# A change to a kernel

A Trainium2 kernel in Tile for eight cores. Each change is traced through the code before it is run; then its result is given, and at the end why.

## The inputs

From the reference program:

~~~python
D_MODEL = 2048
BATCH = 1
SEQ = 512
DEPTH = 1
HEAD_DIM = 128
D_MIX = D_MODEL
D_CONV = D_MIX // 4
D_FOX = (3 * D_MIX) // 8
D_NSA = D_MIX - D_CONV - D_FOX
H_FOX = D_FOX // HEAD_DIM
H_NSA = D_NSA // HEAD_DIM
NSA_KV_HEADS = 2
NSA_GROUP = H_NSA // NSA_KV_HEADS
NSA_KV_DIM = NSA_KV_HEADS * HEAD_DIM
CONV_WIDTH = 3
Q_BLOCK = 128
CMP_LEN = 32
CMP_STRIDE = 16
CMP_HIDDEN = 256
SEL_LEN = 64
SEL_TOPK = 16
WINDOW = 512
REL_BUCKETS = 32
REL_MAX_DIST = 128
NORM_EPS = 1e-6
NEG_BIG = -1e30
FORCED_SCORE = 1e4
N_IN = 4 * D_CONV + 4 * D_FOX + H_FOX + 2 * D_NSA + 6 * NSA_KV_DIM + 3 * H_NSA
kernel_name = "hybrid_conv_fox_nsa_trunk"
_drawn_inputs = setup_float32
def setup_float32(seed: int = 0) -> dict:
    key = jax.random.key(0)
    ks = jax.random.split(key, 18)
    f32 = jnp.float32
    def nrm(k, shape, sc):
        return jax.random.normal(k, shape, f32) * sc
    flat_cmp = CMP_LEN * HEAD_DIM
    return {
        'x': nrm(ks[0], (BATCH, SEQ, D_MODEL), 1.0),
        'c': nrm(ks[1], (BATCH, D_MODEL), 1.0),
        'w_ada': nrm(ks[2], (DEPTH, D_MODEL, 3 * D_MODEL), 0.5 * D_MODEL ** -0.5),
        'b_ada': nrm(ks[3], (DEPTH, 3 * D_MODEL), 0.02),
        'pre_norm': 1.0 + nrm(ks[4], (DEPTH, D_MODEL), 0.05),
        'post_norm': 1.0 + nrm(ks[5], (DEPTH, D_MODEL), 0.05),
        'w_in': nrm(ks[6], (DEPTH, D_MODEL, N_IN), D_MODEL ** -0.5),
        'b_forget': jax.random.uniform(ks[7], (DEPTH, H_FOX), f32, 1.0, 4.0),
        'conv_w': nrm(ks[8], (DEPTH, CONV_WIDTH, D_CONV), CONV_WIDTH ** -0.5),
        'cmp_pe_k': nrm(ks[9], (DEPTH, CMP_LEN, HEAD_DIM), 0.5),
        'cmp_w1_k': nrm(ks[10], (DEPTH, flat_cmp, CMP_HIDDEN), flat_cmp ** -0.5),
        'cmp_w2_k': nrm(ks[11], (DEPTH, CMP_HIDDEN, HEAD_DIM), 2.0 * CMP_HIDDEN ** -0.5),
        'cmp_pe_v': nrm(ks[12], (DEPTH, CMP_LEN, HEAD_DIM), 0.5),
        'cmp_w1_v': nrm(ks[13], (DEPTH, flat_cmp, CMP_HIDDEN), flat_cmp ** -0.5),
        'cmp_w2_v': nrm(ks[14], (DEPTH, CMP_HIDDEN, HEAD_DIM), 2.0 * CMP_HIDDEN ** -0.5),
        'w_out': nrm(ks[15], (DEPTH, D_MIX, D_MODEL), D_MIX ** -0.5),
        'rel_bias': nrm(ks[16], (REL_BUCKETS, H_NSA), 0.5),
    }
def setup_float32(seed=0):
    import zlib
    import numpy as np
    out = dict(_drawn_inputs(seed))
    spreads = {}
    factors = {'post_norm': 3.658, 'cmp_pe_k': 3.112}
    for name, (base, spread) in spreads.items():
        noise = np.random.default_rng([zlib.crc32(name.encode()), seed]).standard_normal(out[name].shape)
        drawn = base * np.exp(spread * noise) if base else spread * noise
        out[name] = __import__('jax').numpy.asarray(drawn.astype(out[name].dtype))
    for name, factor in factors.items():
        out[name] = (out[name] * factor).astype(out[name].dtype)
    return out
def setup_inputs():
    return {k: jnp.asarray(v).astype(jnp.bfloat16) for k, v in setup_float32(0).items()}
~~~

## The kernel

This version passes the check below.

~~~python
import math
import numpy as np
import concourse.bass as bass
from concourse import mybir
F32 = mybir.dt.float32
BF = mybir.dt.bfloat16
AF = mybir.ActivationFunctionType
OP = mybir.AluOpType
AX = mybir.AxisListType
GROUP = [list(range(8))]
NEG = -1.0e30
SCALE = 128 ** -0.5
def input_shard_spec():
    c8 = ("core_a", "core_b", "hbm")
    return {
        "w_out": (None, None, c8),
        "cmp_w1_k": (None, None, ("core_b", "hbm")),
        "cmp_w1_v": (None, None, ("core_b", "hbm")),
    }
def _bucket(n):
    n = np.maximum(n, 0)
    nf = np.maximum(n, 16).astype(np.float32)
    large = 16 + (np.log(nf / np.float32(16)).astype(np.float32) / np.float32(math.log(8.0))
                  * np.float32(16)).astype(np.int32)
    return np.where(n < 16, n, np.minimum(large, 31))
def _tables():
    import ml_dtypes
    bf = ml_dtypes.bfloat16
    m = np.arange(1024)
    dist = 511 - m
    onehot = np.zeros((33, 1024), np.float32)
    b = np.where(dist >= 0, _bucket(dist), 32)
    onehot[b, m] = 1.0
    rev = np.eye(32)[::-1]
    def put(blocks):
        t = np.zeros((128, 128))
        for src, dst in blocks:
            t[32 * src:32 * src + 32, 32 * dst:32 * dst + 32] = rev
        return t
    t0 = put([(3, j) for j in range(4)])
    t1 = put([(3, 0), (3, 1)])
    for j in range(4):
        for base in (0, 32, 64):
            t0[base + j, 32 * j:32 * j + 32] = 1.0
            if j < 2:
                t1[base + 4 + j, 32 * j:32 * j + 32] = 1.0
    t2 = put([(0, 0), (0, 1), (1, 2), (1, 3)])
    t3 = put([(2, 0), (2, 1), (3, 2), (3, 3)])
    ty0 = put([(0, 2), (0, 3)])
    ty5 = put([(1, 0), (1, 1)])
    cx = put([(j, j) for j in range(4)])
    cy = put([(0, 0), (1, 1)])
    tabs = np.concatenate([t0, t1, t2, t3, ty0, ty5, cx, cy], axis=1)
    isv = np.array([[0, 0, 0], [0, 0, 0], [1, 1, 1], [1, 1, 1],
                    [0, 0, 0], [0, 0, 0], [1, 1, 0], [0, 1, 1]], np.float32)
    rows = np.arange(64)
    percore = np.zeros((8, 128, 7), np.float32)
    for r in range(8):
        q = np.where(rows < 32, 32 * r + rows, 256 + 32 * r + rows - 32)
        percore[r, 0:64, 3] = q >= 31
    percore[:, :, 0:3] = isv[:, None, :]
    percore[:, :, 4:7] = 1.0 - isv[:, None, :]
    return onehot.astype(bf), np.eye(128).astype(bf), tabs.astype(bf), percore
def kernel(tc, ins, outs):
    nc = tc.nc
    out = outs[0]
    x = ins["x"][0]
    w_in = ins["w_in"][0]
    w_ada = ins["w_ada"][0]
    onehot_d, ident_d, tabs_d, percore_d = [nc.inline_tensor(t, name=f"tab{i}") for i, t in enumerate(_tables())]
    def after(inst, other):
        tc.add_manual_dep(inst.ins, other.ins.name,
                          mybir.DependencyInfo(mybir.DependencyClass.Sync, mybir.DependencyReason.DATA),
                          reason="dma order")
        return inst
    with (
        tc.sbuf_pool(name="const", bufs=1) as cp,
        tc.psum_pool(name="psum", bufs=1) as pp,
        tc.sbuf_pool(name="work", bufs=2) as wp,
        tc.manual_schedule(),
    ):
        def ct(shape, dt, name, tag=None):
            return cp.tile(shape, dt, name=name, tag=tag or name)
        def mm(shape, dt, name):
            return pp.tile(shape, dt, name=name, tag="mm", bufs=3)
        def ps(shape, dt, name):
            return pp.tile(shape, dt, name=name, tag="s", bufs=3)
        def pt(shape, dt, name):
            return pp.tile(shape, dt, name=name, tag="pt", bufs=2)
        modall = ct([128, 8, 4], F32, "modall")
        xnT = ct([128, 16, 8, 64], BF, "xnT")
        wfg = ct([128, 8, 48], BF, "wfg")
        kvall = ct([128, 8, 3, 512], BF, "kvall")
        fall = ct([6, 2, 8, 32], F32, "fall")
        hidall = ct([64, 8, 62], BF, "hidall")
        qz = ct([128, 8, 192], BF, "qz")
        cv = ct([128, 8, 136], BF, "cv")
        yall = [ct([128, 16, 8, 32], BF, f"yall{i}") for i in range(2)]
        ssall = [ct([128, 9, 2], F32, f"ssall{i}") for i in range(2)]
        fin = [ct([128, 2, 8, 256], BF, f"fin{i}") for i in range(2)]
        dests = [modall, xnT, wfg, kvall, fall, hidall, qz, cv, *yall, *ssall, *fin]
        w_v = w_in.rearrange("(k p) c -> p k c", p=128)
        wada_v = w_ada.rearrange("(k p) (s c) -> p k s c", p=128, s=3)
        with tc.collective(replica_groups=GROUP, shared_outs=[d[:] for d in dests], sems=28) as cc:
            sems = iter(cc.sems)
            def send(dst, src, pat, rearr=False):
                s = next(sems)
                kw = {"rearrange": pat} if rearr else {"repeat": pat}
                inc = cc.remote_dma_broadcast_einops(dst, src, remote_sem=s, **kw)
                cc.wait_inc(s, inc, acquire=[dst])
            ident = ct([128, 128], BF, "ident")
            nc.scalar.dma_start(out=ident[:], in_=ident_d[:, :])
            c16 = ct([16, 128], BF, "c16")
            nc.scalar.dma_start(out=c16[:], in_=ins["c"][0].rearrange("(k p) -> k p", p=128))
            rel = ct([33, 7], BF, "rel")
            nc.vector.memset(rel[:], 0.0)
            nc.vector.memset(rel[32:33, :], NEG)
            nc.scalar.dma_start(out=rel[0:32, 0:6], in_=ins["rel_bias"][:, :])
            pid = nc.partition_id()
            xo = ct([64, 2048], BF, "xo", "t3")
            nc.sync.dma_start(out=xo[:], in_=x[bass.ds(pid * 64, 64), :])
            wada = ct([128, 16, 2, 256], BF, "wada", "big")
            wkv = ct([128, 16, 384], BF, "wkv", "t5")
            off_kv = pid * 384 + 2816 + (pid // 4) * 1542
            cuts = [0, 2, 6, 11, 16]
            def load_ada(q, s):
                nc.sync.dma_start(out=wada[:, 8 * q:8 * q + 8, s, :],
                                  in_=wada_v[:, 8 * q:8 * q + 8, s, bass.ds(pid * 256, 256)])
            def load_kv(q):
                k0, k1 = cuts[q], cuts[q + 1]
                return nc.sync.dma_start(out=wkv[:, k0:k1, :], in_=w_v[:, k0:k1, bass.ds(off_kv, 384)])
            small = ct([18, 128], BF, "small")
            load_ada(0, 0)
            for s in range(2):
                nc.sync.dma_start(out=small[2 * s:2 * s + 2, :],
                                  in_=ins["b_ada"][0, 2048 * s:2048 * s + 2048].rearrange("(r p) -> r p", p=128)[bass.ds(pid * 2, 2), :])
            load_ada(0, 1)
            nc.sync.dma_start(out=small[4:6, :], in_=ins["pre_norm"][0].rearrange("(r p) -> r p", p=128)[bass.ds(pid * 2, 2), :])
            nc.sync.dma_start(out=small[6:18, :], in_=ins["conv_w"][0].rearrange("j (k p) -> (j k) p", p=128))
            load_ada(1, 0)
            onehot = ct([33, 800], BF, "onehot")
            nc.sync.dma_start(out=onehot[:], in_=onehot_d[:, bass.ds(224 - pid * 32, 800)])
            load_ada(1, 1)
            load_kv(0)
            load_kv(1)
            warm = ct([1, 8], F32, "warm")
            nc.vector.memset(warm[:], 0.0)
            nc.scalar.activation(warm[:], warm[:], AF.Tanh)
            th = ct([16, 128], F32, "th")
            nc.scalar.activation(th[:], c16[:], AF.Tanh, scale=0.5)
            cs = ct([16, 128], BF, "cs")
            nc.vector.scalar_tensor_tensor(cs[:], th[:], 1.0, c16[:], OP.add, OP.mult)
            neghalf = ct([128, 4], F32, "neghalf")
            nc.gpsimd.memset(neghalf[:], -0.5)
            sq = ct([64, 2048], BF, "sq", "t2")
            ss = ct([64, 2], F32, "ss")
            nc.scalar.activation(sq[:, 0:1024], xo[:, 0:1024], AF.Square, accum_out=ss[:, 0:1])
            nc.vector.scalar_tensor_tensor(sq[:, 1024:2048], xo[:, 1024:2048], 1.0, xo[:, 1024:2048], OP.mult, OP.mult, accum_out=ss[:, 1:2])
            ms = ct([64, 1], F32, "ms")
            nc.vector.tensor_tensor(ms[:], ss[:, 0:1], ss[:, 1:2], OP.add)
            nc.vector.tensor_scalar(ms[:], ms[:], 1.0 / 2048, 1e-6, OP.mult, OP.add)
            rs = ct([64, 1], F32, "rs")
            nc.gpsimd.tensor_tensor(rs[:], ms[:], neghalf[0:64, 0:1], OP.pow)
            pct = pt([128, 16], BF, "pct")
            nc.tensor.transpose(pct[:], cs[:], ident[0:16, 0:16])
            cT = ct([128, 16], BF, "cT")
            nc.vector.tensor_scalar(cT[:], pct[:], 0.5, None, OP.mult)
            xn = ct([64, 2048], BF, "xn", "t4")
            xoT = ct([128, 16, 64], BF, "xoT")
            pxt = ps([128, 16, 64], BF, "pxt")
            for q in range(2):
                nc.vector.tensor_scalar(xn[:, 1024 * q:1024 * q + 1024], xo[:, 1024 * q:1024 * q + 1024], rs[:], None, OP.mult)
                for k in range(8 * q, 8 * q + 8):
                    nc.tensor.transpose(pxt[:, k, :], xn[:, k * 128:(k + 1) * 128], ident[0:64, 0:64])
            nc.scalar.copy(xoT[:, 0:8], pxt[:, 0:8])
            nc.scalar.copy(xoT[:, 8:16], pxt[:, 8:16])
            def send_x(q):
                k0, k1 = cuts[q], cuts[q + 1]
                send(xnT[:, k0:k1], xoT[:, k0:k1], "R p t f -> S p t R f")
            send_x(0)
            psm = pt([128, 18], BF, "psm")
            nc.tensor.transpose(psm[:], small[:], ident[0:18, 0:18])
            sc = ct([128, 18], F32, "sc")
            nc.vector.tensor_copy(sc[:], psm[:])
            cw = sc[:, 6:18].rearrange("p (j k) -> p j k", j=3)
            pmod = pt([128, 4], F32, "pmod")
            for q in range(2):
                for s in range(2):
                    for k in range(8 * q, 8 * q + 8):
                        for hf in range(2):
                            nc.tensor.matmul(pmod[:, 2 * s + hf:2 * s + hf + 1], wada[:, k, s, hf * 128:hf * 128 + 128], cT[:, k:k + 1],
                                             start=k == 0 and s == 0 and hf == 0, stop=k == 15, skip_group_check=True)
            mod = ct([128, 4], F32, "mod")
            nc.vector.tensor_tensor(mod[:], pmod[:], sc[:, 0:4], OP.add)
            mod_i = nc.vector.scalar_tensor_tensor(mod[:, 2:4], mod[:, 2:4], 1.0, sc[:, 4:6], OP.add, OP.mult)
            send(modall[:], mod[:], "R p f -> S p R f")
            send_x(1)
            send_x(2)
            vb = ct([7, 800], BF, "vb")
            for hf in range(2):
                pv = ps([7, 400], F32, "pv")
                nc.tensor.matmul(pv[:], rel[:], onehot[:, hf * 400:(hf + 1) * 400], start=True, stop=True)
                nc.scalar.copy(vb[:, hf * 400:(hf + 1) * 400], pv[:])
            vd = nc.dram_tensor("vd", [7, 800], BF)
            after(load_kv(2), mod_i)
            load_kv(3)
            wfgo = ct([128, 2, 24], BF, "wfgo")
            wr = w_in.rearrange("(r j p) c -> r p j c", r=8, p=128)
            nc.sync.dma_start(out=wfgo[:, :, 0:6], in_=wr[bass.ds(pid, 1), :, :, 4352:4358].rearrange("o p j c -> (o p) j c"))
            nc.sync.dma_start(out=wfgo[:, :, 6:24], in_=wr[bass.ds(pid, 1), :, :, 7430:7448].rearrange("o p j c -> (o p) j c"))
            nc.sync.dma_start(out=vd[:, :], in_=vb[:])
            percore = ct([128, 7], F32, "percore")
            nc.sync.dma_start(out=percore[:], in_=percore_d[bass.ds(pid, 1), :, :].rearrange("o p c -> (o p) c"))
            wqz = ct([128, 16, 384], BF, "wqz")
            off_qz = pid * 384 + 2048 + ((pid + 2) // 4) * 1542 + ((pid + 2) // 8) * 12
            for q in range(2):
                nc.sync.dma_start(out=wqz[:, 8 * q:8 * q + 8, :], in_=w_v[:, 8 * q:8 * q + 8, bass.ds(off_qz, 384)])
            FX = ct([128, 768], BF, "FX")
            bx = ct([128, 2, 512], BF, "bx")
            by = ct([64, 2, 512], BF, "by")
            for a in range(2):
                o = 256 * (1 - a)
                nc.sync.dma_start(out=bx[:, a], in_=bass.AP(vd, 800 + o, [[800, 4], [1, 32], [1, 512]]))
                nc.sync.dma_start(out=by[:, a], in_=bass.AP(vd, o, [[4000, 2], [1, 32], [1, 512]]))
            nc.sync.dma_start(out=FX[96:128, 0:512], in_=bass.AP(vd, 800 * 6, [[1, 32], [1, 512]]))
            nc.sync.dma_start(out=FX[96:128, 512:768], in_=bass.AP(vd, 800 * 6 + 256, [[1, 32], [1, 256]]))
            bf6 = ct([6, 1], BF, "bf6")
            nc.sync.dma_start(out=bf6[:], in_=ins["b_forget"].rearrange("o h -> h o"))
            tabs = ct([128, 8, 128], BF, "tabs")
            nc.sync.dma_start(out=tabs[:].rearrange("p a f -> p (a f)"), in_=tabs_d[:, :])
            wco = ct([128, 2, 16, 256], BF, "wco", "big")
            wcv = wco[:, 0]
            wo = wco[:, 1]
            nc.sync.dma_start(out=wcv, in_=w_v[:, :, bass.ds(pid * 256, 256)])
            pe = ct([64, 128], BF, "pe")
            nc.sync.dma_start(out=pe[0:32, :], in_=ins["cmp_pe_k"][0])
            nc.sync.dma_start(out=pe[32:64, :], in_=ins["cmp_pe_v"][0])
            w1 = ct([128, 32, 64], BF, "w1", "t1")
            w2 = ct([64, 2, 4, 128], BF, "w2")
            nc.sync.dma_start(out=w2[:, 0], in_=ins["cmp_w2_k"][0].rearrange("(r h) d -> h r d", h=64))
            nc.sync.dma_start(out=w2[:, 1], in_=ins["cmp_w2_v"][0].rearrange("(r h) d -> h r d", h=64))
            cvs = ct([128, 8, 2, 2, 34], BF, "cvs")
            nc.gpsimd.memset(cvs[:, 0, :, 0, 0:2], 0.0)
            ones = ct([1, 128], BF, "ones")
            nc.gpsimd.memset(ones[:], 1.0)
            nc.gpsimd.memset(FX[0:96, :], 0.0)
            zero6 = ct([6, 512], F32, "zero6")
            nc.gpsimd.memset(zero6[:], 0.0)
            G = ct([128, 2, 5], F32, "G")
            nc.gpsimd.memset(G[:], 1.0)
            for i in range(2):
                nc.gpsimd.memset(ssall[i][:, 8], 1e-6)
            Gc = ct([128, 2, 2], F32, "Gc")
            nc.gpsimd.memset(Gc[:], 0.0)
            kcv = ct([128, 3, 512], BF, "kcv")
            nc.gpsimd.memset(kcv[:, 2, 32:512], 0.0)
            o32 = ct([128, 128], F32, "o32")
            nc.gpsimd.memset(o32[:], 1.0 / 32)
            hT = xnT[:].rearrange("p k r f -> p k (r f)")
            kvs = ct([128, 3, 512], BF, "kvs", "t4")
            pk = [mm([128, 512], F32, f"pk{t}") for t in range(3)]
            def kv_mm(k, t):
                nc.tensor.matmul(pk[t][:], wkv[:, k, t * 128:(t + 1) * 128], hT[:, k], start=k == 0, stop=k == 15)
            for k in range(16):
                r, hf = divmod(k, 2)
                shift, scale = modall[:, r, hf:hf + 1], modall[:, r, 2 + hf:3 + hf]
                if k % 4 == 3:
                    nc.scalar.activation(hT[:, k], hT[:, k], AF.Identity, bias=shift, scale=scale)
                else:
                    nc.vector.tensor_scalar(hT[:, k], hT[:, k], scale, shift, OP.mult, OP.add)
                if k == 2:
                    pace = ct([128, 1], BF, "pace")
                    nc.gpsimd.tensor_copy(pace[:], hT[:, 2, 0:1])
                    send_x(3)
                    send(wfg[:], wfgo[:].rearrange("p j c -> p (j c)"), "R p f -> S p R f")
                if k < 12:
                    for t in range(3):
                        kv_mm(k, t)
            for t in range(3):
                for k in range(12, 16):
                    kv_mm(k, t)
            how = ct([128, 16, 2, 32], BF, "how", "t2")
            for a in range(2):
                nc.gpsimd.tensor_copy(how[:, :, a], hT[:, :, bass.ds(256 * a + pid * 32, 32)])
            kts = [wp.tile([128, 512], BF, name="kt", tag="kt", bufs=3) for _ in range(3)]
            nc.scalar.copy(kts[0][:], pk[0][:])
            nc.vector.tensor_copy(kts[1][:], pk[1][:])
            nc.scalar.copy(kts[2][:], pk[2][:])
            wfgk = wfg[:].rearrange("p r (j c) -> p (r j) c", j=2)
            pf = pt([6, 64], F32, "pf")
            for k in range(16):
                nc.tensor.matmul(pf[:], wfgk[:, k, 0:6], how[:, k].rearrange("p a f -> p (a f)"), start=k == 0, stop=k == 15)
            fz = ct([6, 64], F32, "fz")
            nc.vector.tensor_scalar(fz[:], pf[:], bf6[:], None, OP.add)
            fa = ct([6, 64], F32, "fa")
            nc.scalar.activation(fa[:], fz[:], AF.Abs)
            fe = ct([6, 64], F32, "fe")
            nc.scalar.activation(fe[:], fa[:], AF.Exp, scale=-1.0)
            pg = pt([64, 18], F32, "pg")
            for k in range(16):
                nc.tensor.matmul(pg[:], how[:, k].rearrange("p a f -> p (a f)"), wfgk[:, k, 6:24], start=k == 0, stop=k == 15)
            gt = ct([64, 18], F32, "gt")
            nc.scalar.activation(gt[:], pg[:], AF.Tanh, scale=0.5)
            fl = ct([6, 64], F32, "fl")
            nc.scalar.activation(fl[:], fe[:], AF.Ln, bias=1.0)
            nc.scalar.activation(warm[:], warm[:], AF.Tanh)
            qzs = ct([128, 8, 3, 2, 32], BF, "qzs", "t3")
            def kv_form(t):
                pn_ = pt([128, 512], BF, "pnat")
                for b in range(4):
                    nc.tensor.transpose(pn_[:, b * 128:(b + 1) * 128], kts[t][:, b * 128:(b + 1) * 128], ident[:])
                nc.vector.tensor_scalar(kts[t][:], kts[t][:], percore[:, 4 + t:5 + t], None, OP.mult)
                return nc.vector.scalar_tensor_tensor(kvs[:, t], pn_[:], percore[:, t:t + 1], kts[t][:], OP.mult, OP.add)
            def kv_send(t):
                send(kvall[:, :, t], kvs[:, t], "R p f -> S p R f")
            def qz_mm(pq, t, ks):
                for k in ks:
                    nc.tensor.matmul(pq[:], wqz[:, k, t * 128:(t + 1) * 128], hT[:, k], start=k == 0, stop=k == 15)
            def qz_evac(pq, t):
                v = pq[:].rearrange("p (a s f) -> p s a f", a=2, s=8)
                nc.scalar.copy(qzs[:, 0:4, t], v[:, 0:4])
                return nc.vector.tensor_copy(qzs[:, 4:8, t], v[:, 4:8])
            xc = ct([128, 4, 256], BF, "xc")
            pn = ct([128, 256], BF, "pn")
            bgr = ct([1, 256], BF, "bgr")
            wadag = ct([128, 16, 256], BF, "wadag", "t5")
            pq = ps([128, 512], F32, "pq")
            qz_mm(pq, 0, range(0, 2))
            kv_form(0)
            kv_send(0)
            gs = ct([64, 18], F32, "gs")
            nc.vector.tensor_scalar(gs[:], gt[:], 0.5, 0.5, OP.mult, OP.add)
            gso = ct([64, 18], F32, "gso")
            nc.vector.tensor_scalar(gso[:], gs[:], percore[0:64, 3:4], None, OP.mult)
            fm = ct([6, 64], F32, "fm")
            nc.vector.tensor_scalar(fm[:], fz[:], 0.0, None, OP.min)
            fs = ct([6, 2, 32], F32, "fs")
            nc.vector.tensor_tensor(fs[:].rearrange("p a f -> p (a f)"), fl[:], fm[:], OP.subtract)
            send(fall[:], fs[:], "R p t f -> S p t R f")
            qz_mm(pq, 0, range(2, 8))
            kv_form(1)
            kv_send(1)
            qz_mm(pq, 0, range(8, 12))
            ppe = pt([128, 64], BF, "ppe")
            nc.tensor.transpose(ppe[:], pe[:], ident[0:64, 0:64])
            kv_form(2)
            kv_send(2)
            qz_mm(pq, 0, range(12, 16))
            qz_evac(pq, 0)
            nc.vector.tensor_copy(kcv[:, 2, 0:32], ppe[:, bass.ds((pid // 4) * 32, 32)])
            kv = kvall[:].rearrange("p r t f -> p (r t) f")
            for a in range(2):
                rows = slice(32 * a, 32 * a + 32)
                for j, (m0, c0) in enumerate([(2, 4), (2, 5), (1, 1), (1, 2)]):
                    nc.gpsimd.tensor_copy(G[32 * j:32 * j + 32, a, m0:m0 + 3], gs[rows, c0:c0 + 13:6])
                    nc.gpsimd.tensor_copy(Gc[32 * j:32 * j + 32, a, 0:1], gso[rows, 3 + 3 * j:4 + 3 * j])
                for j in range(2):
                    nc.gpsimd.tensor_copy(Gc[32 * j:32 * j + 32, a, 1:2], gso[rows, 15 * j:15 * j + 1])
            pq = ps([128, 512], F32, "pq")
            qz_mm(pq, 1, range(16))
            cum = ct([6, 512], F32, "cum")
            nc.vector.tensor_tensor_scan(cum[:], fall[:].rearrange("p a r f -> p (a r f)"), zero6[:], 0.0, OP.add, OP.add)
            r1 = ct([6, 512], F32, "r1")
            nc.vector.tensor_copy(FX[0:6, 0:512], cum[:])
            nc.vector.tensor_tensor(r1[:], cum[:], FX[0:6, 0:512], OP.subtract)
            nc.vector.tensor_copy(FX[32:38, 0:512], r1[:])
            nc.vector.tensor_tensor(r1[:], r1[:], FX[32:38, 0:512], OP.subtract)
            nc.vector.tensor_copy(FX[64:70, 0:512], r1[:])
            nc.vector.tensor_copy(FX[0:96, 512:768], FX[0:96, 0:256])
            qz_evac(pq, 1)
            pq = ps([128, 512], F32, "pq")
            qz_mm(pq, 2, range(16))
            nc.vector.tensor_copy(kcv[:, 0:2], kv[:, bass.ds(12 + (pid // 4) * 2, 2), :])
            qz_i = qz_evac(pq, 2)
            send(qz[:], qzs[:].rearrange("p s t a f -> p s (t a f)"), "R p S f -> S p R f", rearr=True)
            qzv = qz[:].rearrange("p r (t f) -> p (r t) f", t=3)
            after(nc.sync.dma_start(out=w1[:], in_=ins["cmp_w1_k"][0].rearrange("(l d) h -> d l h", d=128), cond=pid < 4), qz_i)
            nc.sync.dma_start(out=w1[:], in_=ins["cmp_w1_v"][0].rearrange("(l d) h -> d l h", d=128), cond=pid >= 4)
            nc.sync.dma_start(out=wadag[:], in_=wada_v[:, :, 2, bass.ds(pid * 256, 256)])
            nc.sync.dma_start(out=bgr[:], in_=ins["b_ada"][:, bass.ds(pid * 256 + 4096, 256)])
            nc.sync.dma_start(out=pn[:], in_=ins["post_norm"][:, bass.ds(pid * 256, 256)].to_broadcast([128, 256]))
            def conv_steps():
                for t in range(2):
                    pc = mm([128, 512], F32, "pc")
                    for k in range(16):
                        nc.tensor.matmul(pc[:], wcv[:, k, t * 128:(t + 1) * 128], hT[:, k], start=k == 0, stop=k == 15)
                        if k < 15:
                            yield
                    pcv = pc[:].rearrange("p (a s f) -> p a s f", a=2, s=8)
                    pcs = pc[:].rearrange("p (a s f) -> p s a f", a=2, s=8)
                    nc.scalar.copy(cvs[:, 0:4, t, :, 2:34], pcs[:, 0:4])
                    nc.vector.tensor_copy(cvs[:, 4:8, t, :, 2:34], pcs[:, 4:8])
                    nc.vector.tensor_copy(cvs[:, 1:8, t, 0, 0:2], pcv[:, 0, 0:7, 30:32])
                    nc.vector.tensor_copy(cvs[:, 1:8, t, 1, 0:2], pcv[:, 1, 0:7, 30:32])
                    nc.vector.tensor_copy(cvs[:, 0, t, 1, 0:2], pcv[:, 0, 7, 30:32])
                    yield
                send(cv[:], cvs[:].rearrange("p s t a f -> p s (t a f)"), "R p S f -> S p R f", rearr=True)
            conv_gen = conv_steps()
            def fill(gen, n):
                for _ in range(n):
                    next(gen, None)
            cvv = cv[:].rearrange("p r (t a f) -> p (r t) a f", t=2, a=2)
            qs = ct([128, 12, 64], BF, "qs")
            nc.vector.tensor_scalar(qs[:, 0:6], qzv[:, 0:6], SCALE, None, OP.mult)
            nc.vector.tensor_scalar(qs[:, 6:12], qzv[:, 12:18], SCALE, None, OP.mult)
            zt = ct([128, 12, 64], BF, "zt")
            sz = ct([128, 12, 64], BF, "sz")
            def z_silu(i):
                zin = qzv[:, 6 + 12 * i:12 + 12 * i]
                nc.scalar.activation(zt[:, 6 * i:6 * i + 6], zin, AF.Tanh, scale=0.5)
                nc.gpsimd.tensor_scalar(zt[:, 6 * i:6 * i + 6], zt[:, 6 * i:6 * i + 6], 0.5, 0.5, OP.mult, OP.add)
                nc.gpsimd.tensor_tensor(sz[:, 6 * i:6 * i + 6], zt[:, 6 * i:6 * i + 6], zin, OP.mult)
            yT = ct([128, 2, 16, 32], BF, "yT")
            units = [("f", h, 0) for h in range(6)] + [("n", h, br) for h in range(6) for br in range(2)]
            seq = [(a, i) for a in range(2) for i in range(5)]
            st = [dict() for _ in seq]
            po = [None, None]
            po_open = [False, False]
            def fx(a, w):
                return FX[:, 512:512 + w] if a == 0 else FX[:, 0:w]
            def stage_scores(n):
                a, i = seq[n]
                w = 256 if a == 0 else 512
                us = units[4 * i:4 * i + 4]
                R = 32 * len(us)
                S = st[n]["S"] = ps([128, w], F32, "S")
                first = [[(0, fx(a, w))], [(1, fx(a, w)), (4, by[:, a, 0:w])], [(2, bx[:, a, 0:w])], [(3, bx[:, a, 0:w])], [(5, by[:, a, 0:w])]][i]
                for m, (tb, mv) in enumerate(first):
                    kk = 64 if tb >= 4 else 128
                    nc.tensor.matmul(S[0:R], tabs[0:kk, tb, 0:R], mv, start=m == 0, stop=False, skip_group_check=True)
                for j, (kind, h, br) in enumerate(us):
                    q, k = (qs[:, h], kv[:, h]) if kind == "f" else (qs[:, 6 + h], kv[:, 16 + 4 * br + h // 3])
                    nc.tensor.matmul(S[32 * j:32 * j + 32, :], q[:, 32 * a:32 * a + 32], k[:, 0:w], start=False, stop=True,
                                     tile_position=(0, 32 * j), skip_group_check=True)
            def rows_of(n):
                return 64 if seq[n][1] == 4 else 128
            def stage_max(n):
                R = rows_of(n)
                nm = st[n]["nm"] = wp.tile([128, 1], F32, name="nm", tag="nm", bufs=4)
                nc.vector.tensor_reduce(nm[0:R], st[n]["S"][0:R], AX.X, OP.max, negate=True)
            def stage_exp(n):
                a, i = seq[n]
                R = rows_of(n)
                w = 256 if a == 0 else 512
                P = st[n]["P"] = wp.tile([128, 512], BF, name="P", tag="P", bufs=3)
                sm = st[n]["sm"] = wp.tile([128, 1], F32, name="sm", tag="sm", bufs=4)
                nc.scalar.activation(P[0:R, 0:w], st[n]["S"][0:R], AF.Exp, bias=st[n]["nm"][0:R], accum_out=sm[0:R])
            def stage_norm(n):
                a, i = seq[n]
                R = rows_of(n)
                w = 256 if a == 0 else 512
                rc = wp.tile([128, 1], F32, name="rc", tag="rc", bufs=4)
                nc.vector.reciprocal(rc[0:R], st[n]["sm"][0:R])
                P = st[n]["P"]
                nc.vector.tensor_scalar(P[0:R, 0:w], P[0:R, 0:w], rc[0:R], G[0:R, a, i:i + 1], OP.mult, OP.mult)
            def stage_flip(n):
                a, i = seq[n]
                R = rows_of(n)
                nb = 2 if a == 0 else 4
                pT = pt([128, 4, 128], BF, "pT")
                P = st[n]["P"]
                for b in range(nb):
                    nc.tensor.transpose(pT[:, b, 0:R], P[0:R, b * 128:(b + 1) * 128], ident[0:R, 0:R])
                PT = st[n]["PT"] = wp.tile([128, 4, 128], BF, name="PT", tag="PT", bufs=3)
                if n % 3 == 2:
                    nc.vector.tensor_copy(PT[:, 0:nb, 0:R], pT[:, 0:nb, 0:R])
                else:
                    nc.scalar.copy(PT[:, 0:nb, 0:R], pT[:, 0:nb, 0:R])
            def pv_mm(a, dst, lhsT, rhs):
                nc.tensor.matmul(dst, lhsT, rhs, start=not po_open[a], stop=True, skip_group_check=True)
                po_open[a] = True
            def stage_pv(n):
                a, i = seq[n]
                nb = 2 if a == 0 else 4
                PT = st[n]["PT"]
                if po[a] is None:
                    po[a] = mm([128, 12, 32], F32, f"po{a}")
                us = units[4 * i:4 * i + 4]
                for b in range(nb):
                    if i in (2, 3):
                        h = us[0][1]
                        for br in range(2):
                            pv_mm(a, po[a][:, 6 + h:8 + h], kv[:, 18 + 4 * br + h // 3, b * 128:(b + 1) * 128],
                                  PT[:, b].rearrange("p (x y f) -> p y x f", x=2, y=2)[:, br])
                    else:
                        for j, (kind, h, br) in enumerate(us):
                            vt = 6 + h if kind == "f" else 18 + 4 * br + h // 3
                            pv_mm(a, po[a][:, h if kind == "f" else 6 + h], kv[:, vt, b * 128:(b + 1) * 128], PT[:, b, 32 * j:32 * j + 32])
            def pv_cmp(a):
                for (xx, j0, h, nh) in [(0, 0, 1, 2), (0, 2, 3, 2), (1, 0, 0, 1), (1, 1, 5, 1)]:
                    pv_mm(a, po[a][:, 6 + h:6 + h + nh], vc[:, h // 3], PTc[:, a, xx, 32 * j0:32 * j0 + 32 * nh])
            def y_mul(a, h0, h1):
                nc.vector.tensor_tensor(yT[:, a, 4 + h0:4 + h1], po[a][:, h0:h1], sz[:, h0:h1, 32 * a:32 * a + 32], OP.mult)
            def y_send(a, t0, t1):
                send(yall[a][:, t0:t1], yT[:, a, t0:t1], "R p t f -> S p t R f")
            py = [None, None]
            def out_steps(a, order):
                py[a] = mm([128, 2, 256], F32, f"py{a}")
                for i, t in enumerate(order):
                    for b in range(2):
                        nc.tensor.matmul(py[a][:, b], yall[a][:, t, 4 * b:4 * b + 4].rearrange("p r f -> p (r f)"), wo[:, t],
                                         start=i == 0 and b == 0, stop=i == 15, skip_group_check=True)
                    yield
            rst = [None, None]
            def post_a(a):
                ssl = ct([128, 2], F32, f"ssl{a}")
                for b in range(2):
                    jk = wp.tile([128, 256], BF, name="jk", tag="jk", bufs=1)
                    nc.scalar.activation(jk[:], py[a][:, b], AF.Square, scale=2048 ** -0.5, accum_out=ssl[:, b:b + 1])
                send(ssall[a][:, 0:8], ssl[:], "R p f -> S p R f")
                yg = ct([128, 2, 256], F32, f"yg{a}")
                for b in range(2):
                    nc.vector.tensor_tensor(yg[:, b], py[a][:, b], gg[:], OP.mult)
                return yg
            def post_b(a, yg):
                sst = ct([128, 2], F32, f"sst{a}")
                nc.vector.tensor_reduce(sst[:], ssall[a][:].rearrange("p r b -> p b r"), AX.X, OP.add)
                r = ct([128, 2], F32, f"rst{a}")
                nc.gpsimd.tensor_tensor(r[:], sst[:], neghalf[:, 0:2], OP.pow)
                fo = ct([128, 2, 256], BF, f"fo{a}")
                for b in range(2):
                    nc.vector.scalar_tensor_tensor(fo[:, b], yg[:, b], r[:, b:b + 1], xc[:, 2 * a + b], OP.mult, OP.add)
                send(fin[a][:], fo[:], "R p b f -> S p b R f")
                ov = out[0].rearrange("(b p) (r f) -> p b r f", p=128, r=8)
                for b in range(2):
                    (nc.sync if b % 2 == 0 else nc.scalar).dma_start(out=ov[:, 2 * a + b], in_=fin[a][:, b])
            def mlp():
                ph = pt([64, 3, 31], F32, "ph")
                for l in range(32):
                    nc.tensor.matmul(ph[:], w1[:, l], kcv[:, :, l:l + 481:16], start=l == 0, stop=l == 31)
                pb = ct([64, 2], F32, "pb")
                nc.vector.tensor_copy(pb[:, 0:1], ph[:, 2, 0:1])
                nc.vector.tensor_scalar(pb[:, 1:2], pb[:, 0:1], 0.5, None, OP.mult)
                hth = ct([64, 2, 31], F32, "hth")
                nc.scalar.activation(hth[:], ph[:, 0:2], AF.Tanh, bias=pb[:, 1:2], scale=0.5)
                hb = ct([64, 2, 31], F32, "hb")
                nc.vector.tensor_scalar(hb[:], ph[:, 0:2], pb[:, 0:1], None, OP.add)
                hid = ct([64, 62], BF, "hid")
                hid_i = nc.vector.scalar_tensor_tensor(hid[:].rearrange("p (g n) -> p g n", g=2), hth[:], 1.0, hb[:], OP.add, OP.mult)
                send(hidall[:], hid[:], "R p f -> S p R f")
                after(nc.sync.dma_start(out=wo, in_=ins["w_out"][0].rearrange("(k p) c -> p k c", p=128)), hid_i)
                nc.sync.dma_start(out=xc[:], in_=x.rearrange("(b p) c -> p b c", p=128)[:, :, bass.ds(pid * 256, 256)])
            kc = ct([128, 62], BF, "kc")
            vc = ct([31, 2, 128], BF, "vc")
            PTc = ct([31, 2, 2, 128], BF, "PTc")
            def cmp_kv():
                pkc = pt([128, 62], F32, "pkc")
                for r in range(4):
                    nc.tensor.matmul(pkc[:], w2[:, 0, r], hidall[:, r], start=r == 0, stop=r == 3)
                nc.vector.tensor_scalar(kc[:], pkc[:], 0.5, None, OP.mult)
                pvc = pt([31, 2, 128], F32, "pvc")
                for g in range(2):
                    for r in range(4):
                        nc.tensor.matmul(pvc[:, g], hidall[:, 4 + r, g * 31:g * 31 + 31], w2[:, 1, r], start=r == 0, stop=r == 3)
                nc.vector.tensor_scalar(vc[:], pvc[:], 0.5, None, OP.mult)
            def cmp_scores():
                Sc = pt([128, 2, 2, 31], F32, "Sc")
                for a in range(2):
                    nc.tensor.matmul(Sc[:, a, 0], tabs[:, 6], bx[:, a, 31:512:16], start=a == 0, stop=False, skip_group_check=True)
                    nc.tensor.matmul(Sc[:, a, 1], tabs[0:64, 7], by[:, a, 31:512:16], start=False, stop=False, skip_group_check=True)
                    for xx, j, h in [(0, 0, 1), (0, 1, 2), (0, 2, 3), (0, 3, 4), (1, 0, 0), (1, 1, 5)]:
                        nc.tensor.matmul(Sc[32 * j:32 * j + 32, a, xx], qs[:, 6 + h, 32 * a:32 * a + 32], kc[:, (h // 3) * 31:(h // 3) * 31 + 31],
                                         start=False, stop=True, tile_position=(0, 32 * j), skip_group_check=True)
                s4 = Sc[:].rearrange("p a x n -> p (a x) n")
                nmc = ct([128, 4], F32, "nmc")
                nc.vector.tensor_reduce(nmc[:], s4, AX.X, OP.max)
                Pd = ct([128, 4, 31], F32, "Pd")
                nc.vector.tensor_tensor(Pd[:], s4, nmc[:].unsqueeze(2).to_broadcast([128, 4, 31]), OP.subtract)
                nc.scalar.activation(Pd[:], Pd[:], AF.Exp)
                return Pd
            def cmp_norm(Pd):
                smc = ct([128, 4], F32, "smc")
                nc.vector.tensor_reduce(smc[:], Pd[:], AX.X, OP.add)
                nc.vector.reciprocal(smc[:], smc[:])
                nc.vector.tensor_tensor(smc[:], smc[:], Gc[:].rearrange("p a x -> p (a x)"), OP.mult)
                Pc = ct([128, 4, 31], BF, "Pc")
                nc.vector.tensor_tensor(Pc[:], Pd[:], smc[:].unsqueeze(2).to_broadcast([128, 4, 31]), OP.mult)
                return Pc
            def cmp_flip(Pc):
                pTc = pt([31, 4, 128], BF, "pTc")
                for t in range(4):
                    nc.tensor.transpose(pTc[:, t], Pc[:, t], ident[:])
                nc.scalar.copy(PTc[:].rearrange("p a x f -> p (a x) f"), pTc[:])
            cy = ct([128, 4, 2, 34], F32, "cy")
            cz = ct([128, 4, 2, 32], F32, "cz")
            cz2 = ct([128, 4, 2, 32], F32, "cz2")
            czt = ct([128, 4, 2, 32], F32, "czt")
            def conv_gate_a():
                nc.scalar.activation(czt[:], cvv[:, 12:16, :, 2:34], AF.Tanh, scale=0.5)
                nc.gpsimd.tensor_tensor(cy[:], cvv[:, 8:12], cvv[:, 0:4], OP.mult)
                for j in range(3):
                    wj = cw[:, j, :].unsqueeze(2).unsqueeze(3).to_broadcast([128, 4, 2, 32])
                    dst = cz if j == 0 else cz2
                    nc.gpsimd.tensor_tensor(dst[:], cy[:, :, :, j:j + 32], wj, OP.mult)
                    if j:
                        nc.gpsimd.tensor_tensor(cz[:], cz[:], cz2[:], OP.add)
            def conv_gate_b():
                nc.gpsimd.tensor_tensor(cz[:], cz[:], cvv[:, 4:8, :, 2:34], OP.mult)
                nc.gpsimd.tensor_scalar(czt[:], czt[:], 0.5, 0.5, OP.mult, OP.add)
                nc.gpsimd.tensor_tensor(czt[:], czt[:], cvv[:, 12:16, :, 2:34], OP.mult)
                nc.gpsimd.tensor_tensor(yT[:].rearrange("p a t f -> p t a f")[:, 0:4], czt[:], cz[:], OP.mult)
            gg = ct([128, 256], F32, "gg")
            def gate_row():
                pgr = pt([128, 256], F32, "pgr")
                nc.tensor.matmul(pgr[0:32], ones[:, 0:32], bgr[:], start=True, stop=False, tile_position=(0, 0), skip_group_check=True)
                for k in range(16):
                    j = k % 4
                    nc.tensor.matmul(pgr[32 * j:32 * j + 32], cT[:, k:k + 1].to_broadcast([128, 32]), wadag[:, k],
                                     start=1 <= k < 4, stop=k >= 12, tile_position=(0, 32 * j), skip_group_check=True)
                grow = ct([128, 256], F32, "grow")
                nc.vector.tensor_copy(grow[:], pgr[:])
                return grow
            def gate_fold(grow):
                pgb = pt([128, 256], F32, "pgb")
                nc.tensor.matmul(pgb[:], o32[:], grow[:], start=True, stop=True)
                nc.vector.tensor_tensor(gg[:], pgb[:], pn[:], OP.mult)
            def step(n, f1=0, f2=0, gen=None):
                if n < 10:
                    stage_scores(n)
                    stage_max(n)
                if 0 <= n - 2 < 10:
                    stage_flip(n - 2)
                if gen:
                    fill(gen, f1)
                if n < 10:
                    stage_exp(n)
                if 0 <= n - 1 < 10:
                    stage_norm(n - 1)
                if 0 <= n - 3 < 10:
                    stage_pv(n - 3)
                if gen:
                    fill(gen, f2)
            fill(conv_gen, 11)
            step(0, 2, 2, conv_gen)
            step(1, 2, 2, conv_gen)
            z_silu(0)
            step(2, 2, 2, conv_gen)
            mlp()
            step(3, 2, 2, conv_gen)
            z_silu(1)
            step(4, 4, 4, conv_gen)
            y_mul(0, 0, 4)
            cmp_kv()
            conv_gate_a()
            step(5)
            y_mul(0, 4, 6)
            y_send(0, 4, 10)
            Pd = cmp_scores()
            step(6)
            Pc = cmp_norm(Pd)
            grow = gate_row()
            cmp_flip(Pc)
            step(7)
            gate_fold(grow)
            pv_cmp(0)
            y_mul(0, 6, 12)
            y_send(0, 10, 16)
            conv_gate_b()
            y_send(0, 0, 4)
            y_send(1, 0, 4)
            out_a = out_steps(0, list(range(4, 16)) + list(range(4)))
            step(8, 2, 2, out_a)
            y_mul(1, 0, 4)
            step(9, 3, 2, out_a)
            y_mul(1, 4, 6)
            pv_cmp(1)
            y_mul(1, 6, 7)
            y_send(1, 4, 11)
            step(10, 2, 3, out_a)
            y_mul(1, 7, 9)
            fill(out_a, 16)
            ygA = post_a(0)
            out_b = out_steps(1, range(16))
            step(11, 4, 4, out_b)
            y_mul(1, 9, 11)
            y_send(1, 11, 15)
            step(12, 0, 0)
            y_mul(1, 11, 12)
            y_send(1, 15, 16)
            post_b(0, ygA)
            fill(out_b, 16)
            ygB = post_a(1)
            post_b(1, ygB)
~~~

## The check

Each version is built for the chip and then run in the instruction-level simulator with its race detector on. The run must end, and the outputs must be finite and agree with the reference within bounds. A version can fail by a data race, a semaphore race, a deadlock, NaN or inf, wrong values, a read of memory that it has not written, or a refusal by the build. The simulator fills memory that was never written with NaN and refuses most reads of bytes that still belong to an earlier tile. Tile gives a tile its slot at its first write; tiles of one tag take their slots in the order in which the code first writes them, while other ready work may be reordered; a deadlock over slots is found when the kernel is built.

## Change 1, to the kernel above

~~~diff
--- before.py
+++ after.py
@@ -2,6 +2,8 @@
 import numpy as np
 import concourse.bass as bass
 from concourse import mybir
+from concourse.kernels.custom_comms.operand import DstId, remote_transfer
+from concourse.libnrt import PhysicalAddress, get_dma_mask_from_physical, logical_to_physical_core_id
 F32 = mybir.dt.float32
 BF = mybir.dt.bfloat16
 AF = mybir.ActivationFunctionType
@@ -97,7 +99,7 @@
         cv = ct([128, 8, 136], BF, "cv")
         yall = [ct([128, 16, 8, 32], BF, f"yall{i}") for i in range(2)]
         ssall = [ct([128, 9, 2], F32, f"ssall{i}") for i in range(2)]
-        fin = [ct([128, 2, 8, 256], BF, f"fin{i}") for i in range(2)]
+        fin = [ct([128, 8, 2, 256], BF, f"fin{i}") for i in range(2)]
         dests = [modall, xnT, wfg, kvall, fall, hidall, qz, cv, *yall, *ssall, *fin]
         w_v = w_in.rearrange("(k p) c -> p k c", p=128)
         wada_v = w_ada.rearrange("(k p) (s c) -> p k s c", p=128, s=3)
@@ -520,10 +522,21 @@
                 fo = ct([128, 2, 256], BF, f"fo{a}")
                 for b in range(2):
                     nc.vector.scalar_tensor_tensor(fo[:, b], yg[:, b], r[:, b:b + 1], xc[:, 2 * a + b], OP.mult, OP.add)
-                send(fin[a][:], fo[:], "R p b f -> S p b R f")
+                send_first(fin[a][:], fo[:])
                 ov = out[0].rearrange("(b p) (r f) -> p b r f", p=128, r=8)
                 for b in range(2):
-                    (nc.sync if b % 2 == 0 else nc.scalar).dma_start(out=ov[:, 2 * a + b], in_=fin[a][:, b])
+                    nc.sync.dma_start(out=ov[:, 2 * a + b], in_=fin[a][:, :, b], cond=pid == 0)
+            def send_first(dst, src):
+                s = next(sems)
+                for arm in tc.SwitchCoreId([mybir.EngineType.Pool]):
+                    rank = arm.logical % 8
+                    chip = [logical_to_physical_core_id(arm.logical - rank + r, arm.node_id_4, trn_type="TRN2") for r in range(8)]
+                    pa = PhysicalAddress.from_phys(chip[0])
+                    cc.remote_dma_fused([remote_transfer(
+                        dst_ids=[DstId(rid=pa.rid, pnc=pa.pnc)], remote_sem=s.sem, src=src.rearrange("p b f -> p (b f)"), dst=dst[:, rank].rearrange("p b f -> p (b f)"),
+                        dma_engine_mask=get_dma_mask_from_physical(chip[rank], chip[0]))])
+                    if rank == 0:
+                        cc.wait_inc(s, sum(get_dma_mask_from_physical(c, chip[0]).bit_count() for c in chip), acquire=[dst])
             def mlp():
                 ph = pt([64, 3, 31], F32, "ph")
                 for l in range(32):
~~~

### Trace

1. The hunks.
 - Imports: `DstId`, `remote_transfer`, `PhysicalAddress`, `get_dma_mask_from_physical`, `logical_to_physical_core_id`. No buffer is touched.
 - `fin[i]` goes from `[128, 2, 8, 256]` to `[128, 8, 2, 256]` BF. Tag, pool and entry in `dests` stay.
 - `post_b`: `send(...)` becomes `send_first(fin[a][:], fo[:])`. Both output DMAs are now on `nc.sync`, read `fin[a][:, :, b]`, and gain `cond=pid == 0`.
 - New `send_first`: one semaphore from `sems`, a Pool switch over the cores, one transfer to rank 0 per arm, and a wait only in the rank 0 arm.

2. Names and definition order. `send_first` is defined after `post_b`, in the same body. `post_b` is first called near the end, in `post_b(0, ygA)`, so the name is bound by then. `sems`, `cc` and `tc` are all in scope. The imported helpers' bodies are left out, so their exact behaviour rests on their names and arguments.

3. Space. Each `fin[i]` holds 2·8·256·2 = 8192 bytes per partition before, and 8·2·256·2 = 8192 bytes after. No new tile is added.

4. Shapes of the transfer. `fo` is `[128, 2, 256]`, so `src.rearrange("p b f -> p (b f)")` is `[128, 512]`. `dst[:, rank]` is `[128, 2, 256]`, flattened to `[128, 512]`. In `fin` the strides per partition are 512 elements for rank, 256 for b and 1 for f, so (b f) merges into one contiguous 1024-byte run. In the old layout b and f would have been 2048 apart and would not merge, which explains the swapped axes. Rank 0 fills elements 0 to 511, rank 3 fills 1536 to 2047, rank 7 fills 3584 to 4095. These are disjoint and cover all 4096.

5. The output read. `fin[a][:, :, b]` is `[128, 8, 256]`; `ov[:, 2 * a + b]` keeps p, r, f and is `[128, 8, 256]`. For a=0, b=1, r=5, the element is what rank 5 put at `fo[:, 1]`, its columns 1280 to 1535 of row block 1. `fo[:, b]` is formed with `xc[:, 2 * a + b]` of columns `pid * 256`. The same holds for a=1, b=0, block 2. Nothing is transposed by accident. Partitions come from dim 0 on the SBUF side, as the Trainium skill's DMA page requires.

6. Semaphores drawn. The count is `send_x` 4, `modall` 1, `wfg` 1, kv 3, `fall` 1, `qz` 1, `cv` 1, `hidall` 1, `y_send` 7, `ssall` 2, final 2, which makes 24 of `sems=28`. `s = next(sems)` stands outside the arm loop, so all arms share one semaphore. Call a=0 and call a=1 take different ones, so no increment of one can satisfy the other's wait.

7. Does the wait value match the increments on core 0? Arm `rank` sends with mask `get_dma_mask_from_physical(chip[rank], chip[0])`. The wait is `sum(get_dma_mask_from_physical(c, chip[0]).bit_count() for c in chip)`. The same function and argument pairs appear on both sides, one for each of ranks 0, 1, ..., 7, rank 0's own copy included. If each engine in the mask posts one increment, the wait equals the total exactly, and it cannot pass with a share missing. The Trainium skill's DMA page gives the reason for counting engines: each participating engine's last descriptor is an ordered +1 that lands only after its own data. That the fused remote form posts one per mask bit is in code left out. The 16 of a plain local DMA issued from sync or scalar is a different rule (the issuer tops it up where fewer than 16 engines take part), so the mismatch in form is no fault in itself.

8. Is the address on rank 0 right? `chip[r]` is built from `arm.logical - rank + r`; for logical 5, rank 5, this starts at 0. `DstId` is formed from `chip[0]`. `fin` is in `shared_outs`, so the collective knows the destination. `rank == 0` agrees with `pid == 0` in an eight-core group starting at 0.

9. What orders the output DMA after the data? On core 0 the Pool arm holds `cc.wait_inc(s, ..., acquire=[dst])` with `dst` the whole `fin[a][:]`, and the DMA on `nc.sync` reads `fin[a]` later in program order. Tile derives that edge from the acquire. On cores 1 to 7 there is no wait, and nothing arrives in `fin`: every transfer goes to `chip[0]`. Does the DMA there read unwritten memory? `cond=pid == 0` is false on them, so it moves no bytes. The form is the one `w1` uses with `cond=pid < 4` and `cond=pid >= 4`: one of those DMAs is off on every core, and its source is not needed.

10. Write before readiness. `fin[0]` and `fin[1]` have their own tags with one tile each and no local writer. A remote write from rank 6 cannot land on an older tile or an earlier reader. `fo{a}` is likewise one tile per tag, so its source bytes are not reused while the transfer reads them.

11. Can Pool on core 0 block the group? Take the worst case, that the wait holds Pool inside the arm for a=0. It needs `fo0` of all eight ranks, each needing `ssall[0]` from every rank. Core 0 sent that in `post_a(0)`, before `post_b(0)`. All `y_send` calls, down to `y_send(1, 15, 16)`, also precede `post_b(0, ygA)`, so no peer needs anything that core 0's Pool would issue later in order to form `fo0`. After the wait, Pool takes the `ssall[1]` send and the pow of `post_b(1, ygB)`. For a=1 the same chain holds, with nothing behind it. No cycle forms; the cost is only time.

12. Operands. The Pool switch only triggers transfers from SBUF to SBUF, with no PSUM operand. The output DMAs on SP are plain copies of BF to BF with contiguous 512-byte runs: no cast, no accumulate, 128 partitions. Moving b=1 from scalar to sync orders nothing that anything relies on.

13. Who writes `out` on cores 1 to 7? Nobody: the only two writes per call carry `cond=pid == 0`. Before, each core wrote all of `out`, its own copy, since eight writers of one shared buffer would be unordered. Does the check read those seven copies? The printed text says only that outputs must be finite and agree; `input_shard_spec` covers inputs alone. If all copies are read, NaN shows on cores 1 to 7. If the replicated result is taken from the first core, the version is right. No printed line decides between them. On core 0 every row block 0 to 3 and column group 0 to 7 is written.

14. Weighing. Layout, counts, ordering and Pool order all close. The riskiest new access is the read of `fin[a][:, :, b]` on core 0, closed by the acquire on the summed count. The open point is whether seven unwritten copies of `out` are examined; next is the unseen increment rule of the fused transfer. Neither has a printed line against it, so the forecast is a pass, with NaN in the unwritten copies as the main alternative.

Verdict before the run: it passes the check (chance of passing: 69 in 100).

### Result

The version passed the check.

## Why change 1 passed

A near version read memory that it had not written, or went out of bounds:

~~~text
concourse.bass_interp.WorkerFailure: Worker process crashed during simulation: 2 (exit code 1), 3 (exit code 1), 4 (exit code 1), 5 (exit code 1), 6 (exit code 1), 7 (exit code 1), 8 (exit code 1)
Worker 2 raised RuntimeError: Attempt to read data for sbuf tensor fin0_117 (id: 18) accessed memory that's uninitialized
(The other workers' errors are in this exception's `raised`, and on stderr.)
~~~

From that version to this one:

~~~diff
--- before.py
+++ after.py
@@ -526,5 +526,5 @@
                 ov = out[0].rearrange("(b p) (r f) -> p b r f", p=128, r=8)
                 for b in range(2):
-                    nc.sync.dma_start(out=ov[:, 2 * a + b], in_=fin[a][:, :, b])
+                    nc.sync.dma_start(out=ov[:, 2 * a + b], in_=fin[a][:, :, b], cond=pid == 0)
             def send_first(dst, src):
                 s = next(sems)
~~~

The easiest place to break is the output DMA on the seven cores that receive nothing. Every arm of `send_first` names `chip[0]`, so only core 0's `fin[a]` is written, while the `nc.sync.dma_start` reading `fin[a][:, :, b]` stands in code that all eight cores run. `cond=pid == 0` turns it off on the other seven. The near version lacked exactly that argument: workers 2 to 8 crashed, worker 2 reading `fin0_117` as uninitialized, while worker 1 is not listed as crashed. It is likely core 0.

On core 0 the read is ordered by `cc.wait_inc(s, ..., acquire=[dst])`. This holds no engine; it makes later accesses of `fin[a]` wait for the summed count. The sum uses the same mask function and the same pairs as the eight transfers, and each call draws its own slot. Ranks fill 512 elements each, together all 4096 per partition.

The deciding rule comes from the message and the check's text: never-written SBUF must as a rule not be read. In the kernel before the change the broadcast `send(fin[a][:], ...)` filled `fin` on every core, so no condition was needed. This pass does not settle the chip.

The trace in hindsight. The forecast was right. Step 9 decided it: `cond=pid == 0` moves no bytes on the cores whose `fin` stays empty. One phrase there is false: "On cores 1 to 7 there is no wait". The output DMA follows the join, so it waits for the largest count over the arms, and the join pads the other arms up to it.

Step 11 rested on a supposition that the wait holds Pool; by default `cc.wait_inc` executes nothing. Step 7 rested on left-out code for increments per mask bit. Step 13 left open whether unwritten copies of `out` fail the check; they did not.

To carry over. When a broadcast becomes a transfer to one core, check every later read of the destination on the cores that no longer receive it: each must be switched off there, as `cond=pid == 0` does here, unless those bytes of the destination are written there in another way.
